# A change to a kernel

A Trainium2 kernel in raw Bass. Each change is traced through the code before it is run; then its result is given, and at the end why.

## The inputs

From the reference program:

~~~python
D_MODEL = 1024
BATCH = 1
SEQ = 512
DEPTH = 4
N_MIXERS = 3
EPS = 1e-6
N_POOL_LAYERS = (DEPTH + 2) // 3
N_GDN_LAYERS = (DEPTH + 1) // 3
N_MLA_LAYERS = DEPTH // 3
POOL_WIDTH = 2 * D_MODEL
POOL_WINDOWS = (2, 4, 8, 16)
POOL_GROUP = POOL_WIDTH // len(POOL_WINDOWS)
GDN_HEADS = 8
GDN_DK = 128
GDN_DV = 256
GDN_CONV = 4
GDN_CHUNK = 64
GDN_QK = GDN_HEADS * GDN_DK
GDN_V = GDN_HEADS * GDN_DV
GDN_CONV_CH = 2 * GDN_QK + GDN_V
GDN_IN = 2 * GDN_QK + 2 * GDN_V + 2 * GDN_HEADS
MLA_HEADS = 16
MLA_NOPE = 128
MLA_ROPE = 64
MLA_V = 128
MLA_Q_LORA = 768
MLA_KV_LORA = 512
MLA_QK = MLA_NOPE + MLA_ROPE
MLA_WIDTH = MLA_HEADS * MLA_V
MLA_IN = MLA_Q_LORA + MLA_KV_LORA + MLA_ROPE + MLA_WIDTH
ROPE_THETA = 10000.0
Q_BLOCK = 128
DEPTH_2 = 2
CHUNK = 64
QBLOCK = 128
MAX_STREAM_OFFSET = 4096
D_SSD = D_MODEL
SSD_HEADDIM = 64
SSD_HEADS = D_SSD // SSD_HEADDIM
SSD_GROUPS = 4
D_STATE = 128
SSD_CONV = 4
SSD_CHUNK = CHUNK
D_CONV = D_MODEL
CONF_KERNEL = 31
DIFF_HEADS = 8
def setup_inputs(seed=0):
    out = dict(first_inputs(seed))
    for name, value in second_inputs(seed + 1).items():
        if name != "x":
            out[name + "_2"] = value
    return out
def setup_inputs(seed=0):
    import zlib
    import numpy as np
    out = dict(_drawn_inputs(seed))
    spreads = {}
    factors = {'pool_scale': 3.197,
     'gdn_norm_g': 4.18,
     'mla_q_norm_g': 8.0,
     'mla_kv_norm_g': 8.0,
     'a_conv_b_2': 2.768,
     'a_d_skip_2': 2.899,
     'a_dw_b_2': 5.383,
     'a_ln_w_2': 4.267,
     'a_ln_b_2': 8.0,
     'c_q_norm_w_2': 5.064,
     'c_k_norm_w_2': 4.475,
     'c_lq1_2': 4.045,
     'c_lk1_2': 7.879,
     'c_lk2_2': 8.0,
     'c_subln_w_2': 3.91}
    for name, (base, spread) in spreads.items():
        noise = np.random.default_rng([zlib.crc32(name.encode()), seed]).standard_normal(out[name].shape)
        drawn = base * np.exp(spread * noise) if base else spread * noise
        out[name] = __import__('jax').numpy.asarray(drawn.astype(out[name].dtype))
    for name, factor in factors.items():
        out[name] = (out[name] * factor).astype(out[name].dtype)
    return out
~~~

## The kernel

This version passes the check below. Parts that the changes do not touch are left out, as marked.

~~~python
import math
from contextlib import ExitStack
import numpy as np
SEQ, D = 512, 1024
P = 128
KD = D // P
EPS = 1e-6
RING = 4
BANKS = 4
SLOT = 1024
DMA_SCRATCH = 1024
LO_PIECE = 256
# ... lines 13 to 26 left out
class Stream:
    def __init__(self, sections):
        self.sec = {}
        slots, banks, tiles, first, next_bank = [0] * RING, [0] * BANKS, 0, 0, 0
        for name, iters, items in sections:
            s = {"iters": iters, "items": items, "slots0": list(slots), "first": first,
                 "banks0": list(banks), "tiles0": tiles}
            first += iters * len(items)
# ... lines 35 to 64 left out
        pos, before = s["slot"][j]
# ... lines 66 to 70 left out
        b, before, _ = s["tile"][j][m]
        return s["banks0"][b] + before + i * s["per"][1][b]
    def tiles(self, sec, i, j, m):
        s = self.sec[sec]
        _, _, through = s["tile"][j][m]
        return None if through is None else s["tiles0"] + through + i * s["per"][2]
    def plan_ahead(self):
# ... lines 78 to 80 left out
        self.at_start, self.after = [], {x: [] for x in flat}
        for x in flat:
            q = self.pos(x[0], x[2])
            if q in held and (latest is None or flat.index(held[q]) > flat.index(latest)):
                latest = held[q]
            (self.at_start if latest is None else self.after[latest]).append(x)
# ... lines 87 to 96 left out
class Steps:
# ... lines 98 to 101 left out
    def done(self, name):
        self.n += 1
        assert self.counts.setdefault(name, self.n) == self.n, name
        self.counts["per turn"] = max(self.counts.get("per turn", 0), self.n)
        return self.sem, 1
    def of(self, name):
        return self.sem, self.counts.get(name, 1)
    def at(self, name, i=0, ago=0):
        per = self.counts.get("per turn", 1)
        return self.sem, self.counts.get(name, 1) + (i - ago + 1) * per
def program(nc, T, out, counts, layers):
# ... lines 113 to 121 left out
    for kind in layers:
        plan.append((kind, kinds.get(kind, 0)))
# ... lines 124 to 126 left out
    for n, (kind, _) in enumerate(plan):
        SECTIONS += [(f"{name}{n}", iters, items) for name, iters, items in SLOTS.get(kind, [])]
    W = Stream(SECTIONS)
    top = ExitStack()
    with top:
# ... lines 132 to 144 left out
        R = sb("R", [P, SEQ])
        Rt = sb("Rt", [P, SEQ])
        sq = sb("sq", [P, 2, SEQ])
        cst = sb("cst", [P, 2 * P])
        ident = cst[:, 0:P]
        ones = cst[:, P:2 * P]
# ... lines 151 to 155 left out
        def wbank(b):
            return psum[:, BANKS + b, :]
# ... lines 158 to 166 left out
        def load_slot(sp, sec, i, j):
# ... lines 168 to 172 left out
            src = T["weights"][s["first"] + j] if isinstance(i, int) and i == 0 and s["iters"] == 1 else \
                T["weights"][ds(i * len(s["items"]) + (s["first"] + j), 1)].rearrange("a p n -> p (a n)")
# ... lines 175 to 218 left out
        def product(pe, sec, i, j, m, hi, lo, waits=None, k0=0, k1=None, between=None, halves=False):
# ... lines 220 to 222 left out
            k1 = nk if k1 is None else k1
# ... lines 224 to 241 left out
        def tile_done(sec, i, j, m):
            n = W.tiles(sec, i, j, m)
            if n is None:
# ... lines 245 to 252 left out
        def loop(eng, n, body, first=False):
            if first:
                body(0, False)
            if n > 1:
                with eng.Fori(int(first), n - 1) as i:
# ... lines 258 to 302 left out
        def norm(n, gain, summed=False):
# ... lines 304 to 307 left out
            def tile_scalar(act, m):
# ... lines 309 to 311 left out
                if m >= 2:
                    act.wait_ge(*(ve.of(f"summed {max(1, m - 2)}") if summed else te.of(f"sum {m - 2}")))
                act.activation(sq[:, m % 2, :], xT[:, m, :], ACT.Square).then_inc(*ae.done(f"square {m}"))
# ... lines 315 to 327 left out
            def add_square(dve, k):
                if k:
                    dve.wait_ge(*ae.of(f"square {k}"))
                    if k > 1:
                        dve.wait_ge(*ve.of(f"summed {k - 1}"))
                    dve.tensor_tensor(Rt[:, :], sq[:, 0, :] if k == 1 else Rt[:, :], sq[:, k % 2, :], ALU.add)\
                       .then_inc(*ve.done(f"summed {k}"))
            def sum_squares(pe, k):
                emitted["tensor"] = k + 1
                pe.wait_ge(*ae.of(f"square {k}"))
                pe.matmul(wbank(0), ones, sq[:, k % 2, :], start=k == 0, stop=k == KD - 1).then_inc(*te.done(f"sum {k}"))
# ... lines 339 to 341 left out
            def scalar(act):
# ... lines 343 to 346 left out
                act.wait_ge(*te.of(f"sum {KD - 1}"))
# ... lines 348 to 350 left out
                act.activation(R[:, :], Rt[:, :], ACT.Exp, scale=-0.5).then_inc(*ae.done("R"))
            def first_product(pe, sec, i, j):
                first = emitted["tensor"]
                def between(k):
                    if not summed and k >= first:
# ... lines 356 to 360 left out
                if summed:
                    pe.wait_ge(*ve.of(f"summed {KD - 2}"))
                    pe.matmul(wbank(0), ones, Rt[:, :], start=True, stop=False)
                    pe.wait_ge(*ae.of(f"square {KD - 1}"))
                    pe.matmul(wbank(0), ones, sq[:, (KD - 1) % 2, :], start=False, stop=True)\
                      .then_inc(*te.done(f"sum {KD - 1}"))
            def vector(dve):
# ... lines 368 to 373 left out
                dve.wait_ge(*ae.of("R"))
            tails[n] = {"scalar": tile_scalar, "vector": tile_vector, "tensor": tile_tensor}
            return {"scalar": scalar, "vector": vector, "first product": first_product, "then": then}
        def behind(engine, eng, n, m):
            if engine in tails.get(n + 1, {}):
# ... lines 379 to 385 left out
        def merge(*parts):
            out = {"steps": {}}
            for e in ("sync", "gpsimd", "scalar", "vector", "tensor"):
# ... lines 389 to 391 left out
                ss = [s for p in parts for s in p.get("steps", {}).get(e, [])]
# ... lines 393 to 395 left out
        def pool_layer(n, l):
# ... lines 397 to 437 left out
            def tensor(pe):
# ... lines 439 to 444 left out
                for g in range(4):
                    for j in range(8):
                        if g == j == 0:
                            nv["first product"](pe, secs[0], 0, 0)
# ... lines 449 to 455 left out
            def vector(dve):
# ... lines 457 to 460 left out
                def take_u(g, m):
# ... lines 462 to 464 left out
                    dve.tensor_tensor(u[:, m, :], tile(secs[g], m, 0), R[:, :], ALU.mult).then_inc(*taken(secs[g], m, 0))
                def take_gate(g, m):
                    dve.wait_ge(*tile_done(secs[g], 0, 4 + m, 0))
                    dve.tensor_tensor(gate[:, m, :], tile(secs[g], 4 + m, 0), R[:, :], ALU.mult)\
# ... lines 469 to 562 left out
        def even_layer(n, l):
            S = f"even{n}"
            GROUPS, HG, H, TAPS, EARLY = 4, 4, 16, 31, 13
            PADU = TAPS - 1
# ... lines 567 to 569 left out
            ue = sb("e_ue", [P, 2, PADU + SEQ])
# ... lines 571 to 585 left out
            ecs = sb("e_ecs", [P, 2, SEQ])
            Dd = sb("e_D", [P, 2, SEQ])
# ... lines 588 to 593 left out
            conv31 = sb("e_c", [P, KD, SEQ])
            zs = sb("e_zs", [P, KD, SEQ])
            hn = [stg[:, k // 2, 2 + k % 2, :] for k in range(4)] + [ecs[:, k, :] for k in range(2)] + \
                [Dd[:, k, :] for k in range(2)]
            with ExitStack() as until_taps_end:
                area[0] = until_taps_end
                uk = sb("e_uk", [P, GROUPS, PADU + SEQ])
# ... lines 601 to 609 left out
            conv, dw = param("a_conv"), param("a_dw")
# ... lines 611 to 624 left out
            def done(j, m=0):
                return tile_done(S, 0, j, m)
# ... lines 627 to 644 left out
            def summed(dve, m):
                dve.wait_ge(*ae.of(f"squares {m}"))
# ... lines 647 to 658 left out
            def tail_scalar(act, m):
# ... lines 660 to 662 left out
                if m < KD - 1:
                    act.activation(pair[m % 3][:, 0, :], xT[:, m, :], ACT.Square, scale=math.sqrt(EPS))\
                       .then_inc(*ae.done(f"scaled {m}"))
                act.activation(pair[m % 3][:, 1, :], xT[:, m, :], ACT.Square, scale=g1[:, m:m + 1])\
                   .then_inc(*ae.done(f"squares {m}"))
# ... lines 668 to 670 left out
            def sums_tensor(pe):
                last = pair[(KD - 1) % 3]
                pe.wait_ge(*ve.of(f"summed {KD - 2}"))
                pe.matmul(wbank(1), ones, sums[:, 1, :], start=True, stop=False)
                pe.matmul(wbank(3), ones, sums[:, 0, :], start=True, stop=False)
                pe.wait_ge(*ae.of(f"squares {KD - 1}"))
                pe.matmul(wbank(1), ones, last[:, 1, :], start=False, stop=True)
                pe.wait_ge(*ve.of("scaled last"))
                pe.matmul(wbank(3), ones, last[:, 0, :], start=False, stop=True).then_inc(*te.done("norms"))
# ... lines 680 to 686 left out
            def norms_scalar(act):
# ... lines 688 to 690 left out
                act.activation(Rt[:, :], Rt[:, :], ACT.Exp, scale=-0.5).then_inc(*ae.done("R both"))
# ... lines 692 to 694 left out
            def first_norm(act):
                act.wait_ge(*te.of("norms"))
                act.activation(R[:, :], wbank(3), ACT.Ln, scale=1.0 / (D * EPS), bias=bias[:, 0:1])\
                   .then_inc(*ae.done("ln first"))
                act.wait_ge(*ae.of("ln first"))
                act.activation(R[:, :], R[:, :], ACT.Exp, scale=-0.5).then_inc(*ae.done("R first"))
            def norms_vector(dve):
# ... lines 702 to 709 left out
                dve.tensor_copy(Rt[:, :], wbank(1)).then_inc(*ve.done("second sum"))
                dve.wait_ge(*ve.of("second sum"))
# ... lines 712 to 717 left out
                dve.wait_ge(*ae.of("R both"))
# ... lines 719 to 728 left out
                dve.memset(ue[:, :, 0:PADU], 0.0).then_inc(*ve.done("pads of ue"))
                dve.memset(uk[:, :, 0:PADU], 0.0).then_inc(*ve.done("pads of uk"))
                dve.wait_ge(*ae.of("sigmoid 0"))
                dve.tensor_tensor(sg[:, 0, :], sg[:, 0, :], Rt[:, :], ALU.mult).then_inc(*ve.done("sigmoid R"))
                dve.wait_ge(*ve.of("sigmoid R"))
                dve.wait_ge(*ve.of("pads of uk"))
            def residual(dve, k0, k1):
                dve.wait_ge(*ae.of("R first"))
                dve.wait_ge(*ve.of(f"lo {KD - 1}"))
                for k in range(k0, k1):
                    dve.scalar_tensor_tensor(out=xT[:, k, :], in0=xT[:, k, :], scalar=g1[:, k:k + 1], in1=R[:, :],
                                             op0=ALU.mult, op1=ALU.mult).then_inc(*ve.done(f"x {k}"))
            def take_u(dve, c):
# ... lines 742 to 745 left out
                if c > 3 and x == 0:
                    dve.wait_ge(*ve.of(f"conv {c - 4}"))
                dst = uk[:, t, PADU:] if x else ue[:, t % 2, PADU:]
                dve.tensor_tensor(dst, bank(j), sg[:, x, :], ALU.mult).then_inc(*taken(S, j, 0))
            def tap(dve, c, k):
                odd = c % 2
                src = uk[:, c // 2, :] if odd else ue[:, c // 2 % 2, :]
                w, b = dw[:, 32 * c + k:32 * c + k + 1], dw[:, 32 * c + TAPS:32 * c + TAPS + 1]
                here = wbank(2) if odd else wbank(k % 2)
                if k == 0:
                    dve.wait_ge(*free(glu_at(c // 2, 2 * odd + 1)))
                    if c > 1:
                        dve.wait_ge(*ve.of(f"tap {c - 2} {EARLY - 1}" if odd else f"conv {c - 2}"))
                    dve.tensor_scalar(here, src[:, 0:SEQ], w, b, ALU.mult, ALU.add).then_inc(*ve.done(f"tap {c} 0"))
                elif k == 1 and not odd:
                    dve.tensor_scalar(here, src[:, 1:1 + SEQ], w, None, ALU.mult).then_inc(*ve.done(f"tap {c} 1"))
                else:
                    dve.wait_ge(*ve.of(f"tap {c} {k - 1 if odd else k - 2}"))
                    out, old = here, here
                    if k >= (EARLY - 1 if odd else TAPS - 1):
                        out = conv31[:, c, :]
                    if odd and k >= EARLY:
                        old = conv31[:, c, :]
                    dve.scalar_tensor_tensor(out=out, in0=src[:, k:k + SEQ], scalar=w, in1=old, op0=ALU.mult,
                                             op1=ALU.add).then_inc(*ve.done(f"tap {c} {k}"))
            def late_taps(dve, q0, q1):
                for q in range(q0, q1):
                    a, k = 1 + 4 * (q // (TAPS - EARLY)), EARLY + q % (TAPS - EARLY)
                    tap(dve, a, k)
                    tap(dve, a + 2, k)
            def glu_vector(dve, t, other):
                a, b = 2 * t, 2 * t + 1
                take_u(dve, a)
                for k in range(15):
                    tap(dve, a, k)
                    other()
                take_u(dve, b)
                for k in range(15, TAPS):
                    tap(dve, a, k)
                    if k - 15 < EARLY:
                        tap(dve, b, k - 15)
                    other()
                dve.wait_ge(*ve.of(f"tap {a} {TAPS - 1}"))
                dve.tensor_tensor(conv31[:, a, :], conv31[:, a, :], wbank(1), ALU.add).then_inc(*ve.done(f"conv {a}"))
# ... lines 790 to 810 left out
            def dt_vector(dve):
# ... lines 812 to 824 left out
                dve.tensor_scalar(is0, r, 0.0, None, ALU.is_equal).then_inc(*ve.done("is 0"))
                yield
                dve.wait_ge(*ve.of("is 0"))
# ... lines 828 to 892 left out
            def dt_tokens(pe):
                pe.wait_ge(*ae.of("ln first"))
# ... lines 895 to 898 left out
            def dt_sums(pe):
# ... lines 900 to 902 left out
                pe.matmul(wbank(3)[:, 128:192], ones, dts[:, 2, :], start=True, stop=True).then_inc(*te.done("cs"))
# ... lines 904 to 909 left out
            def first_tap(act, g, a):
# ... lines 911 to 914 left out
                act.activation(stg[:, g % 2, x, :], bank(j), ACT.Copy, scale=conv[:, 20 * g + 5 * x + 3:20 * g + 5 * x + 4])\
                   .then_inc(*ae.done(f"{g} tap 3 {x}"))
            def other_taps(dve, g, a):
                x, j = IN_X[a], in_at(g, a)
                for k in (2, 1, 0):
                    s = 3 - k
                    dve.wait_ge(*(ae.of(f"{g} tap 3 {x}") if k == 2 else ve.of(f"{g} tap {k + 1} {x}")))
                    op = dve.scalar_tensor_tensor(out=stg[:, g % 2, x, s:], in0=bank(j)[:, 0:SEQ - s],
                                                  scalar=conv[:, 20 * g + 5 * x + k:20 * g + 5 * x + k + 1],
                                                  in1=stg[:, g % 2, x, s:], op0=ALU.mult, op1=ALU.add)
                    op.then_inc(*(ve.done(f"{g} tap {k} {x}") if k else taken(S, j, 0)))
            def conv_silu(act, g, a):
                x = IN_X[a]
                act.wait_ge(*free(in_at(g, a)))
                act.activation(stg[:, g % 2, x, :], stg[:, g % 2, x, :], ACT.Silu,
                               bias=conv[:, 20 * g + 5 * x + 4:20 * g + 5 * x + 5]).then_inc(*ae.done(f"{g} silu {x}"))
# ... lines 931 to 936 left out
            def work_tensor(pe, i, more, early=None):
                b = i % 2
                pe.wait_ge(*ae.of(f"{i} silu 2"))
                pe.wait_ge(*(ve.of(f"{i - 1} y skip 1") if i else ve.of(f"tap 7 {EARLY - 1}")))
# ... lines 941 to 951 left out
                pe.wait_ge(*(ae.of(f"{i - 1} ln y") if i else ve.of("conv 6")))
                if i == GROUPS - 1:
                    pe.wait_ge(*ae.of("mean"))
# ... lines 955 to 987 left out
                for d in range(2):
                    pe.wait_ge(*ae.of(f"{i} y square {d}"))
                    pe.matmul(wbank(0), ones, ecs[:, d, :], start=d == 0, stop=d == 1).then_inc(*te.done(f"{i} y sum {d}"))
            def y_head(pe, i, h):
# ... lines 992 to 996 left out
                for c in range(NCH):
                    s = slice(c * P, (c + 1) * P)
                    if c:
                        pe.matmul(wbank(b)[r, s], HS[:, c - 1, hc], ecs[:, h % 2, s], start=True, stop=False)
                    last = pe.matmul(wbank(b)[r, s], xd[:, c, hc], Dd[:, h % 2, s], start=c == 0, stop=True)
                last.then_inc(*te.done(f"{i} y {h}"))
            def work_scalar(act, i, between):
# ... lines 1004 to 1006 left out
                for h in range(HG):
# ... lines 1008 to 1010 left out
                    act.activation(ecs[:, h % 2, :], wbank(h % 2), ACT.Exp).then_inc(*ae.done(f"{i} exp cs {h}"))
                    for c in range(NCH):
                        s = slice(c * P, (c + 1) * P)
                        last = act.activation(Dd[:, h % 2, s], wbank(h % 2)[:, s], ACT.Relu, scale=-1.0,
# ... lines 1015 to 1017 left out
                    act.activation(Dd[:, h % 2, :], Dd[:, h % 2, :], ACT.Exp, scale=-1.0)\
                       .then_inc(*ae.done(f"{i} exp d {h}"))
                    between(1 + h)
                for d in range(2):
                    act.wait_ge(*ve.of(f"{i} y z {d}"))
                    act.activation(ecs[:, d, :], yf[:, d, :], ACT.Square).then_inc(*ae.done(f"{i} y square {d}"))
                act.wait_ge(*te.of(f"{i} y sum 1"))
# ... lines 1025 to 1035 left out
            def work_vector(dve, i, between):
# ... lines 1037 to 1047 left out
                        dve.tensor_tensor(dst[:, 2 * h:2 * h + 2, :].rearrange("p c (h v) -> p c h v", h=HG),
                                          wbank(h).rearrange("p (c h v) -> p c h v", c=2, h=HG), c, ALU.mult)\
                           .then_inc(*ve.done(f"{i} {name} {h}"))
                between(0)
                dve.wait_ge(*te.of(f"{i} state 0"))
                dve.tensor_copy(HS[:, 0, :], wbank(2)[:, 0:2 * P]).then_inc(*ve.done(f"{i} state 0"))
                between(1)
                for c in (1, 2):
                    dve.wait_ge(*ve.of(f"{i} state {c - 1}"))
                    e = ecl[:, csc, c:c + 1].rearrange("p h a -> p (h a)").unsqueeze(2).to_broadcast([P, HG, 64])
                    dve.tensor_tensor(HS[:, c, :].rearrange("p (h v) -> p h v", h=HG),
                                      HS[:, c - 1, :].rearrange("p (h v) -> p h v", h=HG), e, ALU.mult)\
                       .then_inc(*ve.done(f"{i} decayed {c}"))
                    dve.wait_ge(*ve.of(f"{i} decayed {c}"))
                    dve.wait_ge(*te.of(f"{i} state {c}"))
                    dve.tensor_tensor(HS[:, c, :], HS[:, c, :], wbank(2 + c % 2)[:, 0:2 * P], ALU.add)\
                       .then_inc(*ve.done(f"{i} state {c}"))
                between(2)
                for h in range(HG):
                    dve.wait_ge(*ae.of(f"{i} exp cs {h}"))
                    dve.tensor_tensor(ecs[:, h % 2, :], ecs[:, h % 2, :], stg[:, b, 3, :], ALU.mult)\
                       .then_inc(*ve.done(f"{i} C exp cs {h}"))
                    dve.wait_ge(*ae.of(f"{i} exp d {h}"))
                    dve.tensor_tensor(Dd[:, h % 2, :], Dd[:, h % 2, :],
                                      cbm[:, :, :].rearrange("p c n -> p (c n)"), ALU.mult).then_inc(*ve.done(f"{i} M {h}"))
                    between(3 + h)
                for d in range(2):
                    dve.wait_ge(*te.of(f"{i} y 3"))
                    dve.scalar_tensor_tensor(out=yf[:, d, :], in0=stg[:, b, d, :], scalar=dskip[:, 2 * i + d:2 * i + d + 1],
                                             in1=wbank(2 + d), op0=ALU.mult, op1=ALU.add)\
                       .then_inc(*ve.done(f"{i} y skip {d}"))
                for d in range(2):
                    dve.wait_ge(*ve.of(f"{i} y skip {d}"))
                    dve.wait_ge(*free(in_at(i, 4 + d)))
                    dve.tensor_tensor(yf[:, d, :], yf[:, d, :], gp[:, b, d, :], ALU.mult).then_inc(*ve.done(f"{i} y z {d}"))
                between(7)
                for d in range(2):
                    dve.wait_ge(*ae.of(f"{i} 1/rms y"))
                    dve.scalar_tensor_tensor(out=yf[:, d, :], in0=yf[:, d, :], scalar=snw[:, 2 * i + d:2 * i + d + 1],
                                             in1=Rt[:, :], op0=ALU.mult, op1=ALU.mult).then_inc(*ve.done(f"{i} y {d}"))
                hi, lo = y_rows(i)
                between(8)
                for d in range(2):
                    dve.wait_ge(*ae.of(f"{i} y hi {d}"))
                    dve.tensor_tensor(lo[d], yf[:, d, :], hi[d].bitcast(F32), ALU.subtract)\
# ... lines 1093 to 1118 stand in the diff
            def ln_silu(act, k):
                act.wait_ge(*ve.of(f"normed {k}"))
                act.activation(conv31[:, k, :], conv31[:, k, :], ACT.Silu, scale=lnw[:, k:k + 1], bias=lnb[:, k:k + 1])\
                   .then_inc(*ae.done(f"silu {k}"))
            def yb_rows(k):
                return (xh[:, k, :], xl[:, k, :]) if k < 6 else (yh[:, k - 4, :], yl[:, k - 4, :])
            def ln_hi(act, k):
                act.wait_ge(*ve.of(f"y {k}"))
                act.wait_ge(*done(in_at(3, 5) if k < 6 else OUTA + 7))
                act.activation(yb_rows(k)[0], conv31[:, k, :], ACT.Copy).then_inc(*ae.done(f"yb hi {k}"))
            def ln_centered(dve, k):
                dve.wait_ge(*ae.of("mean"))
                dve.tensor_tensor(conv31[:, k, :], conv31[:, k, :], R[:, :], ALU.subtract)\
                   .then_inc(*ve.done(f"centered {k}"))
            def ln_normed(dve, k):
                dve.wait_ge(*ae.of("1/std"))
                dve.tensor_tensor(conv31[:, k, :], conv31[:, k, :], R[:, :], ALU.mult).then_inc(*ve.done(f"normed {k}"))
            def ln_y(dve, k):
                dve.wait_ge(*ae.of(f"silu {k}"))
                dve.wait_ge(*free(glu_at(k // 2, 4 + k % 2)))
                dve.tensor_tensor(conv31[:, k, :], conv31[:, k, :], zs[:, k, :], ALU.mult).then_inc(*ve.done(f"y {k}"))
            def ln_lo(dve, k):
                dve.wait_ge(*ae.of(f"yb hi {k}"))
                dve.tensor_tensor(yb_rows(k)[1], conv31[:, k, :], yb_rows(k)[0].bitcast(F32), ALU.subtract)\
                   .then_inc(*ve.done(f"yb lo {k}"))
            def tensor(pe):
                raw_tensor(pe)
                lo_ready_k = [ve.of(f"lo {k}") for k in range(KD)]
                for k in range(KD):
                    product(pe, S, 0, glu_at(0, 2), 0, xh, xl, lo_ready_k, k, k + 1)
                    product(pe, S, 0, glu_at(0, 3), 0, xh, xl, None, k, k + 1)
                for t in range(GROUPS):
                    for j in range(6):
                        if t or j > 3:
                            product(pe, S, 0, glu_at(t, j), 0, xh, xl)
                        if (t, j) == (1, 5):
                            product(pe, S, 0, DT, 0, xh, xl)
                        if (t, j) == (2, 0):
                            dt_tokens(pe)
                        if (t, j) == (2, 5):
                            dt_sums(pe)
                        if (t, j) == (3, 3):
                            dt_rows(pe)
                for a in range(6):
# ... lines 1163 to 1179 left out
                for i in range(GROUPS - 1):
# ... lines 1181 to 1186 left out
                work_tensor(pe, GROUPS - 1, lambda count: fill(rest, count), lambda: ln_var(pe))
                for _ in rest:
                    pass
                for m in range(KD):
                    product(pe, S, 0, OUTB + m, 0, xh, xl, [ve.of(f"yb lo {k}") for k in range(6)])
                end = [[yb_rows(k)[a] for k in (6, 7)] + y_rows(3)[a] for a in range(2)]
                for m in range(KD):
                    product(pe, *out3_at(m), *end, [ve.of(f"yb lo {k}") for k in (6, 7)] +
                            [ve.of(f"3 y lo {k}") for k in range(2)])
                    behind("tensor", pe, n, m)
            def scalar(act):
                act.dma_start(mU[:, :], T["gdn_masks"][:, 0:P]).then_inc(mask_in, 16)
                norms_scalar(act)
                for t in range(GROUPS):
                    for x in range(2):
                        glu_scalar(act, t, x)
                        if (t, x) == (2, 0):
                            dt_scalar(act, 1)
                        if (t, x) == (2, 1):
                            dt_scalar(act, 2)
                        if (t, x) == (3, 0):
                            dt_scalar(act, 3)
                    gate_scalar(act, t)
                    if t == 0:
                        first_norm(act)
                    if t == 1:
                        hi_after(act, S, 0, DT, True)
                        dt_scalar(act, 0)
                for a in range(6):
                    hi_after(act, S, 0, in_at(0, a), True)
                    if a < 4:
                        first_tap(act, 0, a)
                    if 0 < a < 5:
                        conv_silu(act, 0, a - 1)
                    if a >= 4:
                        z_silu(act, 0, a - 4)
                def turn(i):
                    def between(p):
                        if 1 <= p <= 4:
                            hi_after(act, S, 0, in_at(i + 1, p - 1), True)
                            first_tap(act, i + 1, p - 1)
                        if p == 4:
                            for a in range(4):
                                conv_silu(act, i + 1, a)
# ... lines 1231 to 1236 stand in the diff
                for i in range(GROUPS - 1):
                    turn(i)
                def last_between(p):
                    if p == 0:
                        ln_scalar(act, 1)
                    for m in {1: (0, 1), 2: (2,), 3: (3, 4), 4: (5,), 5: (6,)}.get(p, ()):
                        hi_after(act, S, 0, OUTA + m, True)
                    for k in {2: range(4), 4: range(4, KD)}.get(p, ()):
                        ln_silu(act, k)
# ... lines 1246 to 1252 stand in the diff
                    ln_hi(act, k)
                for m in range(KD):
                    hi_after(act, S, 0, OUTB + m, True)
                for m in range(KD):
                    behind("scalar", act, n, m)
                    if m % 2:
                        hi_after(act, S, 0, OUT3 + m // 2, True)
            def vector(dve):
                norms_vector(dve)
                small_work = dt_vector(dve)
                for t in range(GROUPS):
                    glu_vector(dve, t, (lambda: next(small_work, None)) if t >= 2 else (lambda: None))
                    if t == 1:
                        residual(dve, 0, KD)
                for _ in small_work:
                    pass
                for a in range(4):
                    other_taps(dve, 0, a)
                def turn(i):
                    def between(p):
                        if 3 <= p <= 6:
                            other_taps(dve, i + 1, p - 3)
# ... lines 1275 to 1288 stand in the diff
                        for k in {3: range(4), 4: (4, 5), 5: (6, 7)}.get(p, ()):
                            ln_normed(dve, k)
                        if p > 3:
                            ln_y(dve, 2 * p - 8)
                            ln_y(dve, 2 * p - 7)
                        if p > 5:
                            ln_lo(dve, 2 * p - 12)
                            ln_lo(dve, 2 * p - 11)
                        add_tile(dve, S, 0, OUTA + p - 1, 0, p - 1)
                    if p == 7:
                        for k in (6, 7):
                            ln_y(dve, k)
                        for k in (2, 3):
                            ln_lo(dve, k)
                        add_tile(dve, S, 0, OUTA + 6, 0, 6)
                    if p == 8:
                        for k in (4, 5):
                            ln_lo(dve, k)
                work_vector(dve, GROUPS - 1, last_between)
                add_tile(dve, S, 0, OUTA + 7, 0, 7)
                for k in (6, 7):
                    ln_lo(dve, k)
                for m in range(KD):
                    add_tile(dve, S, 0, OUTB + m, 0, m)
                for m in range(KD):
                    behind("vector", dve, n, m)
                    add_tile(dve, *out3_at(m), m)
            def sync(sp):
                load_slots(S)(sp)
            def gpsimd(pool):
                split_slots(S)(pool)
            tails[n] = {"scalar": tail_scalar, "vector": tail_vector}
            x_ready.append([tile_taken(*out3_at(m)) for m in range(KD)])
            return {"sync": sync, "gpsimd": gpsimd, "scalar": scalar, "tensor": tensor, "vector": vector}
        def gdn_layer(n, l):
            S = f"gdn{n}"
            nv = norm(n, param("norm_g1"), True)
            H, DV, BA = 8, 256, 0
            pre = sb("pre", [P, 4, 3 + SEQ])
            gs = sb("gs", [P, 2, SEQ])
            kb = sb("g_k", [P, 2, SEQ])
            qv = sb("g_qv", [P, 3, SEQ])
            kdec = sb("kdec", [P, NCH, P])
            kkc = sb("kkc", [P, NCH, P])
            vb = sb("vb", [P, NCH, DV])
# ... lines 1334 to 1360 left out
            qsq, ksq, ro = sq[:, 0, :], sq[:, 1, :], Rt[:, :]
            conv = param("gdn_conv")
# ... lines 1363 to 1370 left out
            halves = {i: [(h, x) for h, x in GDN_OUTS.get(i, [])] for i in range(H)}
# ... lines 1372 to 1381 left out
            def done(j, m=0):
                return tile_done(S, 0, j, m)
# ... lines 1384 to 1397 left out
            def gate_vector(dve):
# ... lines 1399 to 1403 left out
                dve.tensor_tensor(zrow[:, :], bank(BA)[0:16, :], R[0:16, :], ALU.mult).then_inc(*taken(S, BA, 0))
# ... lines 1405 to 1422 left out
                dve.tensor_scalar(is0, r, 0.0, None, ALU.is_equal).then_inc(*ve.done("is 0"))
                dve.wait_ge(*ve.of("is 0"))
# ... lines 1425 to 1488 left out
            def g_sums(pe):
# ... lines 1490 to 1493 left out
                pe.matmul(wbank(0)[:, 96:128], ones, gts[:, 2, :], start=True, stop=True).then_inc(*te.done("G"))
# ... lines 1495 to 1500 left out
            def take_in(dve, x, i):
                j = in_at(i, x)
                dve.wait_ge(*done(j))
                dve.tensor_tensor(pre[:, x, 3:], bank(j), R[:, :], ALU.mult).then_inc(*taken(S, j, 0))
            def take_z(dve, i, d):
                j = z_at(i, d)
                dve.wait_ge(*done(j))
                dve.tensor_tensor(gs[:, d, :], bank(j), R[:, :], ALU.mult).then_inc(*taken(S, j, 0))
            def tap(dve, x, i, k):
                w = conv[:, 16 * i + 4 * x + k:16 * i + 4 * x + k + 1]
                dst = stream(x, i)
                if k == 0:
                    dve.wait_ge(*free(in_at(i, x)))
                    dve.tensor_scalar(dst, pre[:, x, 0:SEQ], w, None, ALU.mult).then_inc(*ve.done(f"{i} tap 0 {x}"))
                else:
                    dve.wait_ge(*ve.of(f"{i} tap {k - 1} {x}"))
                    dve.scalar_tensor_tensor(out=dst, in0=pre[:, x, k:k + SEQ], scalar=w, in1=dst, op0=ALU.mult,
                                             op1=ALU.add).then_inc(*ve.done(f"{i} tap {k} {x}"))
            def take_and_taps(dve, x, i):
                take_in(dve, x, i)
                yield
                for k in range(4):
                    tap(dve, x, i, k)
# ... lines 1524 to 1537 left out
            def silu(act, x, i):
                act.wait_ge(*ve.of(f"{i} tap 3 {x}"))
# ... lines 1540 to 1543 left out
            def q_square(act, i):
# ... lines 1545 to 1547 left out
                act.activation(qsq, stream(QQ, i), ACT.Square, scale=math.sqrt(DV * 128 * EPS))\
                   .then_inc(*ae.done(f"{i} q square"))
            def work_tensor(pe, i, more):
# ... lines 1551 to 1560 left out
                def quarters(b, left, right, name):
                    for c in range(NCH):
                        out = wbank(b)[LO, c * 64:(c + 1) * 64]
                        if right is None:
# ... lines 1565 to 1661 left out
                pe.matmul(wbank(1), ones, osq[:, 0, :], start=True, stop=True).then_inc(*te.done(f"{i} o sum"))
            def work_scalar(act, i):
# ... lines 1664 to 1671 left out
                for c in range(NCH):
                    last = act.activation(ksq[:, c * P:(c + 1) * P], wbank(0)[:, c * P:(c + 1) * P], ACT.Square,
                                          accum_out=ssk[:, c:c + 1])
                last.then_inc(*ae.done(f"{i} k squares"))
# ... lines 1676 to 1680 left out
                act.wait_ge(*ae.of(f"{i} k squares"))
# ... lines 1682 to 1714 left out
                for d in range(2):
                    act.activation(osq[:, d, :], wbank(2 + d), ACT.Square).then_inc(*ae.done(f"{i} o square {d}"))
                if i < H - 1:
                    q_square(act, i + 1)
                act.wait_ge(*te.of(f"{i} o sum"))
# ... lines 1720 to 1724 left out
            def work_vector(dve, i, fill, y_before):
# ... lines 1726 to 1732 left out
                dve.wait_ge(*ae.of(f"{i} k squares"))
# ... lines 1734 to 1826 left out
                dve.wait_ge(*ae.of(f"{i} q square"))
                dve.wait_ge(*ae.of(f"{i} o square 0"))
                dve.tensor_tensor(osq[:, 0, :], osq[:, 0, :], qsq, ALU.add).then_inc(*ve.done(f"{i} o half summed"))
                dve.wait_ge(*ve.of(f"{i} o half summed"))
                dve.wait_ge(*ae.of(f"{i} o square 1"))
# ... lines 1832 to 1873 left out
            def tensor(pe):
                nv["first product"](pe, S, 0, BA)
# ... lines 1876 to 1902 left out
                for i in range(H):
                    rest = pieces(i)
                    counts_of = dict(zip(SITES, PIECES.get(i, PIECES_BETWEEN)))
# ... lines 1906 to 1927 left out
            def vector(dve):
# ... lines 1929 to 1931 left out
                tap(dve, K, 0, 0)
                next(gates)
                for k in range(1, 4):
                    tap(dve, K, 0, k)
# ... lines 1936 to 1938 left out
                for k in range(4):
                    tap(dve, QQ, 0, k)
                dve.wait_ge(masks_in, 16)
                for i in range(H):
                    taking = behind_vector(dve, i)
                    takes = TAKES.get(i, TAKES_BETWEEN)
                    def fill(site):
                        for _ in range(takes.get(site, 0)):
# ... lines 1947 to 1988 left out
        def mla_layer(n, l):
# ... lines 1990 to 2019 left out
            xr, xt = sq[:, 0, :], sq[:, 1, :]
# ... lines 2021 to 2025 left out
            off_q = [sum(range(t + 1)) * P for t in range(NCH)]
            off_k = [sum(NCH - u for u in range(t)) * P for t in range(NCH)]
            FRONT, BEHIND = MLA_FRONT, MLA_BEHIND
            IN0 = CKV + 1 + CQ
            first, k_at, v_at, q_at, g_at, out_at = [], [IN0], {0: IN0 + 1}, [IN0 + 5], [IN0 + 3], {}
            j = IN0 + 8
            for i in range(PAIRS):
                first.append(j)
# ... lines 2034 to 2058 left out
            def c_take(dve, t):
                dve.wait_ge(*tile_done(S, 0, c_slot(t), 0))
                dve.tensor_tensor(c[t], tile(S, c_slot(t), 0), R[:, :], ALU.mult).then_inc(*taken(S, c_slot(t), 0))
# ... lines 2062 to 2071 left out
            def c_vector(dve):
# ... lines 2073 to 2082 left out
                dve.tensor_tensor(krx, tile(S, CKV, 0), R[:, :], ALU.mult).then_inc(*taken(S, CKV, 0))
# ... lines 2084 to 2103 left out
            def c_square(act, t):
                if t >= 2:
                    act.wait_ge(*tb.at(f"sum {t - 2}"))
                act.wait_ge(*free(c_slot(t)))
                act.activation(sq[:, t % 2, :], c[t], ACT.Square).then_inc(*ab.done(f"square {t}"))
            def c_factor(act, q):
                t = CKV + CQ - 1 if q else CKV - 1
                act.wait_ge(*tb.at(f"sum {t}"))
# ... lines 2112 to 2146 left out
            def c_sum(pe, t):
                q = t >= CKV
                pe.wait_ge(*ab.at(f"square {t}"))
                pe.matmul(wbank(int(q)), ones, sq[:, t % 2, :], start=t in (0, CKV), stop=t in (CKV - 1, CKV + CQ - 1))\
                  .then_inc(*tb.done(f"sum {t}"))
            def c_tensor(pe):
                nv["first product"](pe, S, 0, 0)
# ... lines 2154 to 2250 left out
            def gate_take(dve, i, x):
                dve.wait_ge(*tile_done(S, 0, g_at[i] + x, 0))
                dve.tensor_tensor(gs[:, x, :], tile(S, g_at[i] + x, 0), R[:, :], ALU.mult).then_inc(*taken(S, g_at[i] + x, 0))
# ... lines 2254 to 2327 left out
            def work_scalar(act, i):
                for x in range(2 * NCH):
# ... lines 2330 to 2334 left out
                    if x == 5 and i:
                        used(act, first[i])
                if i in FRONT:
                    used(act, first[i] + 1)
                elif i:
                    v_evac(act, i, range(NCH))
                    used(act, first[i] + 1)
# ... lines 2342 to 2351 left out
            def work_vector(dve, i):
# ... lines 2353 to 2358 left out
                def normalize(x):
# ... lines 2360 to 2362 left out
                    dve.reciprocal(ri[:, x:x + 1], rs[:, x:x + 1]).then_inc(*ve.done(f"{i} 1/sum {x}"))
                    dve.wait_ge(*ve.of(f"{i} 1/sum {x}"))
# ... lines 2365 to 2447 left out
        def odd_layer(n, l):
# ... lines 2449 to 2486 left out
            off_q = [sum(range(t + 1)) * P for t in range(NCH)]
            off_k = [sum(NCH - u for u in range(t)) * P for t in range(NCH)]
# ... lines 2489 to 2501 left out
            def take(dve, j, dst):
                dve.wait_ge(*tile_done(S, 0, j, 0))
                dve.tensor_tensor(dst, tile(S, j, 0), R[:, :], ALU.mult).then_inc(*taken(S, j, 0))
# ... lines 2505 to 2526 left out
            def tables_tensor(pe):
                pe.wait_ge(*vbs.at("lq lk"))
                pe.matmul(wbank(3)[:, 0:2], ones[0:64, :], lam[0:64, 0:2], start=True, stop=True)\
                  .then_inc(*tb.done("lam"))
            def prep_bank(i, step):
                return wbank(3) if i else wbank({"sum 0": 1, "sum 1": 2, "sums q": 3, "turn 0": 1, "turn 1": 2,
                                                 "turn 2": 3, "turn 3": 1}[step])
            def k_sum(pe, i, x):
                pe.wait_ge(*ae.of(f"{i} square {x}"))
# ... lines 2536 to 2539 left out
                pe.matmul(prep_bank(i, f"sum {x}"), halves, rr[:, x, :], start=True, stop=True)\
                  .then_inc(*te.done(f"{i} sum {x}"))
            def q_sums(pe, i):
                pe.wait_ge(*ae.of(f"{i} square 3"))
# ... lines 2544 to 2560 left out
            def square(act, i, x):
# ... lines 2562 to 2564 left out
                act.activation(rr[:, x, :], xq[:, x, :], ACT.Square).then_inc(*ae.done(f"{i} square {x}"))
            def ln_k(act, i, x):
                act.wait_ge(*te.of(f"{i} sum {x}"))
                if i:
                    act.wait_ge(*ve.of(f"{i - 1} normed {x}"))
                act.activation(rk[:, x, :], prep_bank(i, f"sum {x}"), ACT.Ln, scale=1.0 / 64, bias=bias[:, 0:1])\
# ... lines 2571 to 2584 left out
            def cos(dve, i, x):
                if x < 2:
                    dve.wait_ge(*te.of(f"{i} sum {x}"))
# ... lines 2588 to 2591 left out
            def sin(dve, i, x):
                dve.wait_ge(*te.of(f"{i} turned {x}"))
                dve.wait_ge(*ae.of(f"{i} square {x}"))
# ... lines 2595 to 2737 left out
            def work_scalar(act, i):
                last_turn = i == PAIRS - 1
                first = turn_at(i)
# ... lines 2741 to 2746 left out
                def o_squares(hd):
                    act.wait_ge(*ae.of(f"{i} o copy {hd}"))
                    for t in range(NCH):
                        act.activation(sq[:, hd, t * P:(t + 1) * P], ot[:, hd, t, :], ACT.Square,
                                       accum_out=oss[:, hd * NCH + t:hd * NCH + t + 1])\
                           .then_inc(*ae.done(f"{i} o square {hd} {t}"))
                for x, (hd, t, m) in enumerate(X):
# ... lines 2754 to 2758 left out
                    if x in (4, 8, 12):
                        hi_after(act, S, 0, first + x // 4 - 1, True)
                    if x in (6, 10) and not last_turn:
                        square(act, i + 1, (x - 6) // 4)
                hi_after(act, S, 0, first + 3, True)
# ... lines 2764 to 2771 left out
                else:
# ... lines 2773 to 2775 left out
                    hi_after(act, S, 0, first + 4, True)
                    square(act, i + 1, 2)
# ... lines 2778 to 2780 left out
                    hi_after(act, S, 0, first + 5, True)
                    square(act, i + 1, 3)
                    ln_q(act, i + 1)
                act.wait_ge(*ae.of(f"{i} o square 1 3"))
# ... lines 2785 to 2791 left out
                for j in ((36, 37, 38, 39) if last_turn else (first + 6, first + 7)):
# ... lines 2793 to 2797 left out
            def work_vector(dve, i):
# ... lines 2799 to 2803 left out
                def normalize(x):
# ... lines 2805 to 2808 left out
                    dve.reciprocal(ri[:, x:x + 1], rs[:, x:x + 1]).then_inc(*ve.done(f"{i} 1/sum {x}"))
                    dve.wait_ge(*ve.of(f"{i} 1/sum {x}"))
# ... lines 2811 to 2813 left out
                    else:
                        dve.tensor_scalar(ri[:, x:x + 1], ri[:, x:x + 1], lam[:, 6:7], None, ALU.mult)\
                           .then_inc(*ve.done(f"{i} lam/sum {x}"))
                        dve.wait_ge(*ve.of(f"{i} lam/sum {x}"))
# ... lines 2818 to 2906 left out
            def tensor(pe):
                nv["first product"](pe, S, 0, 0)
# ... lines 2909 to 2928 left out
            def scalar(act):
                hi_after(act, S, 0, 0, True)
                square(act, 0, 0)
                hi_after(act, S, 0, 1, True)
                square(act, 0, 1)
# ... lines 2934 to 2937 left out
                square(act, 0, 2)
                square(act, 0, 3)
# ... lines 2940 to 2992 left out
        def credit(eng, engine):
            for st in stages:
                for s in st.get("steps", {}).get(engine, []):
                    eng.sem_inc(s.sem, s.counts.get("per turn", 1))
# ... lines 2997 to 3052 left out
def gdn_order():
    order = [("ba",), ("K", 0), ("Q", 0), ("V0", 0)]
    for i in range(8):
        order += [("V1", i)] + ([("K", i + 1), ("Q", i + 1)] if i < 7 else []) + [("z", i, 0), ("z", i, 1)]
        order += [("out", h, x) for h, x in GDN_OUTS.get(i, [])]
        order += [("V0", i + 1)] if i < 7 else []
    return order + [("end", x) for x in range(4)]
SLOTS = {
    "pool": [("pool_g0_", 1, [(8, 1)] * 8 + [(4, 2)] * 2)] +
            [(f"pool_g{g}_", 1, [(8, 1)] * 8 + [(4, 2)] * 6) for g in (1, 2, 3)] + [("pool_g4_", 1, [(4, 2)] * 4)],
    "gdn": [("gdn", 1, [{"out": (2, 4), "end": (4, 2)}.get(slot[0], (8, 1)) for slot in gdn_order()])],
# ... lines 3064 to 3166 left out
def lay_out_weights(layers, A):
    seen, slots = {}, []
    for kind in layers:
        l = seen[kind] = seen.get(kind, -1) + 1
        shapes = [s for _, iters, items in SLOTS.get(kind, []) for _ in range(iters) for s in items]
# ... lines 3172 to 3231 left out
def constants():
    p, x = np.arange(P)[:, None], np.arange(P)[None, :]
    c = {"identity": p == x, "ones": p + x >= 0, "upper": x >= p, "-strict lower": -1.0 * (x < p),
# ... lines 3235 to 3246 left out
    return {"odd_masks": np.concatenate([m.astype(np.float32) for m in odd_masks], axis=1),
            "mla_masks": np.where(x > p, NEG, 0.0).astype(np.float32),
            "consts": np.concatenate([c[k].astype(np.float32) for k in ("identity", "ones")], axis=1),
# ... lines 3250 to 3268 left out
~~~

## The check

Each version is built for the chip and then run in the instruction-level simulator with its race detector on. The run must end, and the outputs must be finite and agree with the reference within bounds. A version can fail by a data race, a semaphore race, a deadlock, NaN or inf, wrong values, a read of memory that it has not written, or a refusal by the build. The simulator fills memory that was never written with NaN and refuses most reads of bytes that still belong to an earlier tile.

## Change 1, to the kernel above

~~~diff
--- before.py
+++ after.py
@@ -1093,26 +1093,34 @@
                        .then_inc(*ve.done(f"{i} y lo {d}"))
             def ln_mean(pe):
                 pe.wait_ge(*ae.of(f"{GROUPS - 2} ln y"))
-                pe.wait_ge(*ve.of(f"tap 7 {TAPS - 1}"))
-                for k in range(KD):
-                    last = pe.matmul(wbank(0), ones, conv31[:, k, :], start=k == 0, stop=k == KD - 1)
-                last.then_inc(*te.done("mean"))
+                pe.wait_ge(*ve.of("conv sum 6"))
+                pe.matmul(wbank(0), ones, R[:, :], start=True, stop=True).then_inc(*te.done("mean"))
+            def square_at(k):
+                return (sq, ue[:, :, 0:SEQ], ecs, Dd)[k // 2][:, k % 2, :]
+            def conv_sum(dve, x):
+                a, b = ((0, 1), (None, 2), (None, 3), (None, 4), (None, 6), (None, 5), (None, 7))[x]
+                dve.wait_ge(*(ve.of(f"conv sum {x - 1}") if x else ae.of("R first")))
+                dve.tensor_tensor(R[:, :], R[:, :] if x else conv31[:, a, :], conv31[:, b, :], ALU.add)\
+                   .then_inc(*ve.done(f"conv sum {x}"))
+            def square_sum(dve, a, b):
+                if b == a + 1:
+                    dve.wait_ge(*ae.of(f"square {b}"))
+                else:
+                    dve.wait_ge(*ve.of(f"squares {b} {b + 1}"))
+                dve.tensor_tensor(square_at(a), square_at(a), square_at(b), ALU.add).then_inc(*ve.done(f"squares {a} {b}"))
             def ln_var(pe):
-                for k in range(KD):
-                    pe.wait_ge(*ae.of(f"square {k}"))
-                    pe.matmul(wbank(1), ones, sq[:, k % 2, :], start=k == 0, stop=k == KD - 1)\
-                      .then_inc(*te.done(f"sum {k}"))
+                for a in (0, 4):
+                    pe.wait_ge(*ve.of(f"squares {a} {a + 2}"))
+                    pe.matmul(wbank(1), ones, square_at(a), start=a == 0, stop=a == 4).then_inc(*te.done(f"sum {a}"))
             def ln_scalar(act, part):
                 if part == 0:
                     act.wait_ge(*te.of("mean"))
                     act.activation(R[:, :], wbank(0), ACT.Copy, scale=1.0 / D).then_inc(*ae.done("mean"))
                 if part == 1:
                     for k in range(KD):
-                        if k >= 2:
-                            act.wait_ge(*te.of(f"sum {k - 2}"))
                         act.wait_ge(*ve.of(f"centered {k}"))
-                        act.activation(sq[:, k % 2, :], conv31[:, k, :], ACT.Square).then_inc(*ae.done(f"square {k}"))
-                    act.wait_ge(*te.of(f"sum {KD - 1}"))
+                        act.activation(square_at(k), conv31[:, k, :], ACT.Square).then_inc(*ae.done(f"square {k}"))
+                    act.wait_ge(*te.of("sum 4"))
                     act.activation(R[:, :], wbank(1), ACT.Ln, scale=1.0 / D, bias=bias[:, 3:4]).then_inc(*ae.done("ln"))
                     act.wait_ge(*ae.of("ln"))
                     act.activation(R[:, :], R[:, :], ACT.Exp, scale=-0.5).then_inc(*ae.done("1/std"))
@@ -1231,6 +1239,8 @@
                         if p == 5:
                             hi_after(act, S, 0, in_at(i + 1, 4), True)
                     work_scalar(act, i, between)
+                    if i == GROUPS - 2:
+                        ln_scalar(act, 0)
                     z_silu(act, i + 1, 0)
                     hi_after(act, S, 0, in_at(i + 1, 5), True)
                     z_silu(act, i + 1, 1)
@@ -1246,7 +1256,6 @@
                     if 3 <= p <= 5:
                         for k in (2 * p - 6, 2 * p - 5):
                             ln_hi(act, k)
-                ln_scalar(act, 0)
                 work_scalar(act, GROUPS - 1, last_between)
                 hi_after(act, S, 0, OUTA + 7, True)
                 for k in (6, 7):
@@ -1275,14 +1284,26 @@
                         first, count = {0: (0, 1), 1: (1, 1), 2: (2, 1), 3: (3, 1), 4: (4, 2), 5: (6, 1), 6: (7, 2),
                                         7: (9, 3)}.get(p, (0, 0))
                         late_taps(dve, 12 * i + first, 12 * i + first + count)
+                        if i == GROUPS - 2:
+                            for x in {0: (0,), 1: (1,), 2: (2,), 3: (3,), 4: (4,), 7: (5, 6)}.get(p, ()):
+                                conv_sum(dve, x)
                     work_vector(dve, i, between)
                 for i in range(GROUPS - 1):
                     turn(i)
                 def last_between(p):
                     if p == 0:
-                        for k in range(KD):
+                        for k in range(4):
+                            ln_centered(dve, k)
+                        square_sum(dve, 0, 1)
+                    if p == 1:
+                        for k in (4, 5):
+                            ln_centered(dve, k)
+                        square_sum(dve, 2, 3)
+                        for k in (6, 7):
                             ln_centered(dve, k)
                     if p == 2:
+                        for a, b in ((0, 2), (4, 5), (6, 7), (4, 6)):
+                            square_sum(dve, a, b)
                         for m in range(2):
                             add_tile(dve, S, 0, OUTA + m, 0, m)
                     if 3 <= p <= 6:
~~~

### Trace

1. The diff, hunk by hunk.
- Hunk 1: `ln_mean` becomes one ones-matmul of R into wbank(0). New `square_at` spreads 8 squares over sq, ue, ecs and Dd. New `conv_sum` accumulates conv31 rows into R on the Vector engine. New `square_sum` adds squares in a tree. `ln_var` becomes two matmuls into wbank(1). `ln_scalar` part 1 loses its per-pair PE waits and waits for "sum 4".
- Hunks 2 and 3: `ln_scalar(act, 0)` moves from after all turns to inside turn 2, before `z_silu(act, 3, 0)`.
- Hunk 4: in Vector turn 2, conv sums 0..4 run at p = 0..4, and 5 and 6 at p = 7. In the last group, centering and square sums are spread over p = 0, 1, 2.

2. Is R free when conv sum 0 overwrites it? The printed even-layer readers of R before that are in `residual`, on the Vector engine itself, at t == 1 of the glu loop. `conv_sum(0)` waits `ae.of("R first")`, so the ACT write of R is over. `work_vector` and `other_taps` read Rt or no factor at all. No conflict appears in the printed lines.

3. Does the sum take all eight rows, after they are final? The order of b is 1, 2, 3, 4, 6, 5, 7, with a = 0 first, so each row is taken once. Rows 0, 2, 4 and 6 end with `conv {a}` inside `glu_vector`. Odd rows end in `late_taps`. TAPS - EARLY is 18, so q = 0..17 serves rows 1 and 3, and q = 18..35 serves rows 5 and 7. Turn 1 at p = 4 runs q = 12+4 and 12+5, i.e. 16 and 17, which ends rows 1 and 3. Turn 2 runs q = 24..35; p = 7 has (9, 3), i.e. q = 33, 34, 35. Rows 5 and 7 end at q = 35, with k = 13 + 35 % 18 = 30. Program order is right for every row.

4. Are those reads also ordered by a wait, as a same-engine read-after-write needs? For x = 0, the wait on "R first" says nothing of rows 0 and 1. However, the late taps of turn 2 at p = 0 come first, and each runs `dve.wait_ge(*ve.of(f"tap {c} {k - 1 if odd else k - 2}"))`. `Steps.done` numbers all steps on one counter in emission order, so a wait for tap 5 18 (k = 19 at q = 24) has a count above tap 1 30 and every glu step. Rows 0 and 1 are closed. Rows 2, 3, 4 and 6 are closed by the same counts.

5. Rows 5 and 7 at p = 7. Call the count of tap 5 29 N. The emitted sequence at the end of `late_taps` is:
- tap 5 29: count N.
- tap 7 29: count N+1.
- tap 5 30: waits N, writes conv31[:, 5, :], count N+2.
- tap 7 30: waits N+1, writes conv31[:, 7, :], count N+3.
- conv sum 5: waits `ve.of("conv sum 4")`, reads R and conv31[:, 5, :], count N+4.
- conv sum 6: waits conv sum 5, i.e. N+4, reads conv31[:, 7, :].

Conv sum 4 was issued at p = 4, many steps before, so its count is well below N. The strongest wait the engine has passed before conv sum 5 is N+1. Tap 5 30 is N+2.

6. Can another line supply the missing wait? The block at p = 7 goes straight from `late_taps(...)` to `if i == GROUPS - 2:` and `conv_sum(dve, x)`. `other_taps` runs only for p 3..6, and the waits of `y z` come before the taps are issued. `conv_sum` picks either the previous conv sum or "R first", never a tap. The old `ln_mean` had `pe.wait_ge(*ve.of(f"tap 7 {TAPS - 1}"))`, which covered tap 5 30 as well; that wait is removed. The Trainium skill's VectorE page states that the pipeline DRAIN does not make a same-engine read-after-write safe and that a semaphore is needed. It also reports that one intervening Vector op, here tap 7 30, removed the stale read in measurement. That makes wrong silicon values unlikely, but it is not a semaphore order, and a race detector follows semaphores. The printed late taps show the same discipline: tap 5 30 waits for tap 5 29 even though tap 7 29 stands between them. So conv sum 5's read of conv31[:, 5, :] is unordered with the write by tap 5 30.

7. Row 7: conv sum 6 waits N+4, above tap 7 30's N+3, so that read is ordered. R itself is ordered through the chain of conv sums. `ln_mean` waits for conv sum 6, then ACT waits for te "mean" before overwriting R, and centering waits for ae "mean". These close.

8. Does moving `ln_scalar(act, 0)` form a cycle? ACT stops for te "mean" after `work_scalar(2)`. PE needs "2 ln y", which `work_scalar(2)` supplies, and conv sum 6, in Vector between(7). Before between(7) the Vector engine needs `y z` (z_silu of group 2, earlier) and taps of group 3 that ACT started at its p = 1..4. The placement of `ln_mean` among PE products is left out; no cycle shows in the printed lines.

9. Square buffers. Squares 4..7 go to ecs and Dd. Their group 2 readers ended before ACT passed `te.of("2 y sum 1")`. The next writers, "3 exp cs 0" and the Relu into Dd, follow between(1)'s predecessor on ACT: `last_between(0)` presumably sits ahead of the h loop, in omitted lines. There ACT waits for "sum 4", behind squares 4 6, after every read. For ue, its last readers are conv 6's taps, well below the "centered" counts that ACT waits for. In `square_sum`, (0,1), (2,3), (4,5), (6,7) wait for the later ACT square; (0,2) waits squares 2 3, and (4,6) waits squares 6 7, each above its other operand's count. These close.

10. Could `ln_var` deadlock? It needs squares 4 6, issued at Vector p = 2, after the Vector engine waits for "3 state 0" to "3 state 2". If PE calls `early` before the state matmuls, there is a cycle. The place of that call is left out, so nothing is concluded from it.

11. Weighing. The one fault shown by printed lines is certain on every schedule: conv sum 5 reads row 5 with no wait covering tap 5 30. It is met in turn 2, before the last group where the uncertain point of step 10 lies. Values would probably still be right, so the failure is expected as a report of the race detector on conv31[:, 5, :]. The remaining doubt is whether the detector treats two back-to-back-but-one Vector ops as ordered. The forecast is a data race.

Verdict before the run: it fails with a data race (chance of passing: 17 in 100).

### Result

The version failed with a data race.

~~~text
RaceCondition: Single-core race (core 0)
READ(e_c) without proper synchronization with prior op WRITE(e_c) which is DVE instruction #2096, but this READ is only synchronized with DVE instructions through #2095.
Prior Instruction I-10089 : DVE TensorScalarPtr wait:S[even5_vector]>=425 out=[dt.float32@e_c_set+2560:[[4096, 128], [1, 512]]] in=[dt.float32@e_uk_set+1114:[[2168, 128], [1, 512]], dt.float32@par_set+539:[[653, 128], [1, 1]], dt.float32@e_c_set+2560:[[4096, 128], [1, 512]]] op0=AluOpType.mult reverse0=False op1=AluOpType.add reverse1=False apply_transpose=False is_tensor_scalar_addr=False is_scalar_tensor_tensor=True is_tensor_tensor_scan=False negate_second_output=False  update:S[even5_vector]++1
Current Instruction I-10093 : DVE TensorTensor wait:S[even5_vector]>=404 out=[dt.float32@R_set:[[512, 128], [1, 512]]] in=[dt.float32@R_set:[[512, 128], [1, 512]], dt.float32@e_c_set+2560:[[4096, 128], [1, 512]]] op=AluOpType.add  update:S[even5_vector]++1
~~~

## Trying a fix

Step 5 found it. The message's READ at `e_c_set+2560` is row 5 (5 × 512) in conv sum 5, whose wait of 404 is conv sum 4; the unsynchronised WRITE is `tap 5 30`, whose own wait of 425 is step 5's N. Conv sum 5 must wait for that tap.

~~~diff
--- before.py
+++ after.py
@@ -1101,4 +1101,6 @@
                 a, b = ((0, 1), (None, 2), (None, 3), (None, 4), (None, 6), (None, 5), (None, 7))[x]
                 dve.wait_ge(*(ve.of(f"conv sum {x - 1}") if x else ae.of("R first")))
+                if b == 5:
+                    dve.wait_ge(*ve.of(f"tap {b} {TAPS - 1}"))
                 dve.tensor_tensor(R[:, :], R[:, :] if x else conv31[:, a, :], conv31[:, b, :], ALU.add)\
                    .then_inc(*ve.done(f"conv sum {x}"))
~~~

The new wait asks for count N+2, which covers `tap 5 30` and conv sum 4. Conv sum 6 already waits past `tap 7 30`, and rows 0 to 4 and 6 are covered by earlier tap waits. The wait names a step issued earlier on the same engine, so it adds no cycle and no count. The risk left is a hidden deadlock if the left-out call of `early` precedes the state products; that seems less likely than a pass. Chance of passing: 85 in 100.

The patched version passed the check.

The pass confirms the cause: the one added wait cures the fault, since it names the write that conv sum 5 reads. It only keeps conv sum 5 from starting before that tap completes, as the data requires. Waiting in the p = 7 block, before `conv_sum(dve, x)`, would serve as well. The deadlock feared over `early`, whose call is left out, did not appear; the patched version was not run on a chip.

## Why change 1 failed

The deciding rule, in the race message and on the Trainium skill's VectorE page, is that program order on Vector does not order a read after a write. Before the change, the wait of `ln_mean` for the last tap of row 7 protected row 5 too.

Harm on a chip is not settled: one Vector op stands between the pair, and that page's report on such an op covers only its measured cases.

The trace in hindsight. The forecast was right, and steps 5 and 6 decided it.

Step 2 is false in "The printed even-layer readers of R before that are in `residual`": `first_norm` also reads R on ACT, in its Exp. The wait for "R first" covers that read, so the step's finding stands.

Step 9 rests on a guess about where `last_between(0)` sits ("presumably"). Steps 8 and 10 rest on left-out lines. The patched version, which adds only one wait, ended its run without deadlock, which settles the doubt of step 10 for the simulator.

To carry over. When a Vector instruction reads a buffer that Vector also writes, as after a reader moves there from another engine, check that its own wait, one that Vector has already passed, or an explicit drain on Vector before the read covers the last write of each row that it reads. Compare that write's count with the highest count waited for up to the read, even when both stand in program order.
